# A change to a kernel

A Trainium2 kernel in raw Bass. Each change is traced through the code before it is run; then its result is given, and at the end why.

## The inputs

From the reference program:

~~~python
D_MODEL = 1024
BATCH = 1
SEQ = 1024
DEPTH = 2
DEC_BATCH = 8
DEC_SEQ = 1
PAST_LEN = 2048
PAGE_SIZE = 128
N_MIXERS = 2
N_MLA_LAYERS = (DEPTH + N_MIXERS - 1) // N_MIXERS
N_SWA_LAYERS = DEPTH // N_MIXERS
NORM_EPS = 1e-6
NEG_INF = -1e30
MLA_HEADS = 16
Q_LORA = 512
KV_LORA = 256
QK_NOPE = 128
QK_ROPE = 64
V_HEAD = 128
ROPE_THETA = 10000.0
MLA_QBLOCK = 128
MLA_WIDTH = MLA_HEADS * V_HEAD
MLA_IN = Q_LORA + KV_LORA + QK_ROPE + MLA_WIDTH
MLA_SCALE = 1.0 / math.sqrt(QK_NOPE + QK_ROPE)
SWA_HEADS = 16
SWA_KV_HEADS = 4
SWA_GROUP = SWA_HEADS // SWA_KV_HEADS
SWA_HEAD_DIM = 64
WINDOW = 128
SWA_Q = SWA_HEADS * SWA_HEAD_DIM
SWA_KV = SWA_KV_HEADS * SWA_HEAD_DIM
SWA_IN = 2 * SWA_Q + 2 * SWA_KV
SWA_SCALE = 1.0 / math.sqrt(SWA_HEAD_DIM)
kernel_name = 'hybrid_mla_swa_sink_decoder_step'
_drawn_inputs = setup_inputs
def setup_inputs(seed: int = 0) -> dict:
    key = jax.random.key(seed)
    ks = jax.random.split(key, 24)
    n_pages = PAST_LEN // PAGE_SIZE
    n_used = DEC_BATCH * n_pages
    n_phys = (5 * n_used + 3) // 4
    swa_buf = min(WINDOW, PAST_LEN)
    def nrm(k, shape, scale=1.0):
        return jax.random.normal(k, shape, jnp.float32) * scale
    def gain(k, shape):
        return 1.0 + 0.05 * jax.random.normal(k, shape, jnp.float32)
    perm = jax.random.permutation(ks[0], n_phys)
    page_table = perm[:n_used].reshape(DEC_BATCH, n_pages).astype(jnp.int32)
    return {
        'x_prompt': nrm(ks[1], (BATCH, SEQ, D_MODEL)),
        'x_sample': nrm(ks[2], (DEC_BATCH, DEC_SEQ, D_MODEL)),
        'cache_ckv': nrm(ks[3], (N_MLA_LAYERS, n_phys, PAGE_SIZE, KV_LORA)),
        'cache_kpe': nrm(ks[4], (N_MLA_LAYERS, n_phys, PAGE_SIZE, QK_ROPE)),
        'state_swa_k': nrm(ks[5], (N_SWA_LAYERS, DEC_BATCH, swa_buf, SWA_KV_HEADS, SWA_HEAD_DIM)),
        'state_swa_v': nrm(ks[6], (N_SWA_LAYERS, DEC_BATCH, swa_buf, SWA_KV_HEADS, SWA_HEAD_DIM)),
        'page_table': page_table,
        'pre_norm': gain(ks[7], (DEPTH, D_MODEL)),
        'post_norm': gain(ks[8], (DEPTH, D_MODEL)),
        'mla_w_in': nrm(ks[9], (N_MLA_LAYERS, D_MODEL, MLA_IN), D_MODEL ** -0.5),
        'mla_q_norm': gain(ks[10], (N_MLA_LAYERS, Q_LORA)),
        'mla_w_qb': nrm(ks[11], (N_MLA_LAYERS, Q_LORA, MLA_HEADS, QK_NOPE + QK_ROPE), Q_LORA ** -0.5),
        'mla_kv_norm': gain(ks[12], (N_MLA_LAYERS, KV_LORA)),
        'mla_w_uk': nrm(ks[13], (N_MLA_LAYERS, KV_LORA, MLA_HEADS, QK_NOPE), KV_LORA ** -0.5),
        'mla_w_uv': nrm(ks[14], (N_MLA_LAYERS, KV_LORA, MLA_HEADS, V_HEAD), KV_LORA ** -0.5),
        'mla_w_o': nrm(ks[15], (N_MLA_LAYERS, MLA_WIDTH, D_MODEL), MLA_WIDTH ** -0.5),
        'swa_w_in': nrm(ks[16], (N_SWA_LAYERS, D_MODEL, SWA_IN), D_MODEL ** -0.5),
        'swa_sinks': nrm(ks[17], (N_SWA_LAYERS, SWA_HEADS)),
        'swa_w_o': nrm(ks[18], (N_SWA_LAYERS, SWA_Q, D_MODEL), SWA_Q ** -0.5),
    }
def setup_inputs(seed=0):
    import zlib
    import numpy as np
    out = dict(_drawn_inputs(seed))
    spreads = {}
    factors = {}
    for name, (base, spread) in spreads.items():
        noise = np.random.default_rng([zlib.crc32(name.encode()), seed]).standard_normal(out[name].shape)
        drawn = base * np.exp(spread * noise) if base else spread * noise
        out[name] = __import__('jax').numpy.asarray(drawn.astype(out[name].dtype))
    for name, factor in factors.items():
        out[name] = (out[name] * factor).astype(out[name].dtype)
    return out
~~~

## The kernel

This version passes the check below. Parts that the changes do not touch are left out, as marked.

~~~python
from contextlib import ExitStack
import concourse.bass as bass
from concourse import mybir
P = 128
D = 1024
SEQ, DEC = 1024, 8
TOK = SEQ + DEC
NT = SEQ // P
KT = D // P
CH = TOK // 3
H = 16
QL, KVL, ROPE, NOPE = 512, 256, 64, 128
PAST, PAGE = 2048, 128
NPG = PAST // PAGE
# ... lines 15 to 19 left out
PGW = KVL + ROPE
# ... lines 21 to 26 left out
R32 = mybir.dt.float32r
# ... lines 28 to 31 left out
ds = bass.ds
def ge(eng, sem, value):
    if not isinstance(value, int) or value > 0:
        eng.wait_ge(sem, value)
def pairs(eng, n, body):
    body(0)
    if n > 1:
        with eng.Fori(1, n) as i:
            body(i)
# ... lines 41 to 69 left out
def job_matmuls(nc, w, slot, ps, bank, xh, xl, k0, start, stop):
    for k in range(KT):
        first, last = start and k == 0, stop and k == KT - 1
# ... lines 73 to 82 left out
def phase_mla_in(nc, a, g):
    ps = g.ps
    with ExitStack() as st:
        def sb(name, shape, dt=F32):
            return st.enter_context(nc.sbuf_tensor(name, shape, dt))
        def sem(name):
            return st.enter_context(nc.semaphore(name))
# ... lines 90 to 98 left out
        stat = sb("a_stat", [P, 2, 3])
        consts_in, consts_made = sem("a_consts_in"), sem("a_consts_made")
        x_in = [sem(f"a_x_in{u}") for u in range(2)]
        squared, rooted, inverted, scaled = sem("a_squared"), sem("a_rooted"), sem("a_inverted"), sem("a_scaled")
# ... lines 103 to 142 left out
        def _(act):
# ... lines 144 to 191 left out
            for c in range(6):
                ge(act, ss_done, c + 1)
                width = QL if c < 3 else KVL
# ... lines 195 to 332 left out
N_PT = sum(m + 1 for m in range(GRP))
N_BEFORE = [sum(k + 1 for k in range(m)) for m in range(GRP)]
def pt_bank(m, c):
    return 4 + (N_BEFORE[m] + c) % 2
def phase_mla_heads(nc, a, g):
    ps = g.ps
    with ExitStack() as st:
        def sb(name, shape, dt=F32):
            return st.enter_context(nc.sbuf_tensor(name, shape, dt))
        def sem(name):
            return st.enter_context(nc.semaphore(name))
# ... lines 344 to 351 left out
        prob = sb("b_prob", [P, 2, SEQ])
        pth, ptl = sb("b_pth", [P, NT * 2 * P], R32), sb("b_ptl", [P, NT * 2 * P], R32)
        ov, oh, ol = sb("b_ov", [P, 2, 2 * P]), sb("b_oh", [P, 2, 2 * P], R32), sb("b_ol", [P, 2, 2 * P], R32)
        stat = sb("b_stat", [P, 2, 4])
# ... lines 356 to 363 left out
        scored, maxed, exped, inverted, normed = (sem("b_scored"), sem("b_maxed"), sem("b_exped"),
                                                  sem("b_inverted"), sem("b_normed"))
        turned, pt_hi, pt_lo = sem("b_turned"), sem("b_pt_hi"), sem("b_pt_lo")
        mixed, gated, o_hi, o_lo = sem("b_mixed"), sem("b_gated"), sem("b_o_hi"), sem("b_o_lo")
# ... lines 368 to 388 left out
        def _(sp):
# ... lines 390 to 398 left out
            def body(i):
                for u in range(2):
                    load_gate(2 * i + u, u)
                    load(2 * i + u + 2)
# ... lines 403 to 407 left out
        def _(pool):
# ... lines 409 to 416 left out
            def cut_output(h, m):
# ... lines 418 to 420 left out
                nc.gpsimd.tensor_tensor(oh[:, v, :], ov[:, v, :], g.ones[:, 0:1].to_broadcast([P, 2 * P]),
                                        ALU.mult).then_inc(o_hi, 1)
# ... lines 423 to 443 left out
        def _(act):
            ge(act, mask_in, 16)
            nc.scalar.activation(maskr[:], mask[:], ACT.Copy).then_inc(mask_ok, 1)
            def project(h, u, j):
                what, c = PJ[j]
                n = N_PJ * h + j
                cols = slice(c * CH, (c + 1) * CH)
                if what == "qn":
                    ge(act, pj_done, n + 1)
                    if c == 2:
                        nc.scalar.activation(g.qs_nope[:, ds(h, 1), :].rearrange("p a n -> p (a n)"),
                                             ps[:, 7, CH - DEC:CH], ACT.Copy, scale=MLA_SCALE).then_inc(kept, 1)
                    nc.scalar.activation(qh[:, u, cols], ps[:, 7, 0:CH], ACT.Copy, scale=MLA_SCALE).then_inc(pj_hi, 1)
                elif what == "qr":
                    ge(act, pj_rot, 3 * h + c + 1)
                    nc.scalar.activation(qr[0:ROPE, u, cols], rot[:, 2, :], ACT.Copy, scale=MLA_SCALE).then_inc(pj_hi, 1)
                    if c == 2:
                        nc.scalar.activation(g.qs_rope[:, ds(h, 1), :].rearrange("p a n -> p (a n)"),
                                             rot[:, 2, CH - DEC:CH], ACT.Copy, scale=MLA_SCALE).then_inc(kept, 1)
# ... lines 463 to 466 left out
            def attend(h, u, what, m):
                if what == "score":
# ... lines 469 to 471 left out
                    nc.scalar.activation(prob[:, r, 0:keys],
                                         ps[:, 2 * r:2 * r + 2, :].rearrange("p b n -> p (b n)")[:, 0:keys],
                                         ACT.Exp, bias=stat[:, r, 0:1], accum_out=stat[:, r, 1:2]).then_inc(exped, 1)
                elif what == "turn":
                    ge(act, mixed, GRP * h + m)
                    for c in range(m + 1):
                        cols, n = (512 if c < m else 384), N_PT * h + N_BEFORE[m] + c
                        ge(act, turned, n + 1)
                        nc.scalar.activation(pth[:, c * 512:c * 512 + cols], ps[:, pt_bank(m, c), 0:cols], ACT.Copy).then_inc(pt_hi, 1)
            for j in range(N_PJ):
                project(0, 0, j)
            def body(i):
                for u in range(2):
                    h = 2 * i + u
                    head_steps(lambda what, m: attend(h, u, what, m), lambda j: project(h + 1, 1 - u, j))
            pairs(act, H // 2, body)
        @block.vector
        def _(dve):
            def project(h, u, j):
                what, c = PJ[j]
                n = N_PJ * h + j
                cols = slice(c * CH, (c + 1) * CH)
# ... lines 494 to 498 left out
                elif what == "qr":
                    ge(dve, pj_done, n + 1)
                    ge(dve, kept, 2 * h)
                    nc.vector.tensor_tensor(rot[:, 0, :], ps[0:ROPE, 7, 0:CH], g.cs[0:ROPE, cols], ALU.mult).then_inc(pj_mul, 1)
                    nc.vector.tensor_tensor(rot[:, 1, :], ps[ROPE:P, 7, 0:CH], g.cs[ROPE:P, cols], ALU.mult).then_inc(pj_mul, 1)
# ... lines 504 to 514 left out
            def norm(h, m):
                n, r, keys = Q_TILES * h + m, m % 2, (m + 1) * P
                ge(dve, exped, n + 1)
                nc.vector.reciprocal(stat[:, r, 2:3], stat[:, r, 1:2]).then_inc(inverted, 1)
                ge(dve, inverted, n + 1)
                nc.vector.tensor_scalar(prob[:, r, 0:keys], prob[:, r, 0:keys], stat[:, r, 2:3], None,
                                        ALU.mult).then_inc(normed, 1)
            def attend(i, u, what, m):
                h = 2 * i + u
                if what == "score":
                    n, r, keys = Q_TILES * h + m, m % 2, (m + 1) * P
                    ge(dve, scored, n + 1)
                    nc.vector.tensor_reduce(stat[:, r, 0:1],
                                            ps[:, 2 * r:2 * r + 2, :].rearrange("p b n -> p (b n)")[:, 0:keys],
                                            AX.X, ALU.max, negate=True).then_inc(maxed, 1)
# ... lines 530 to 532 left out
                elif what == "turn":
                    for c in range(m + 1):
                        cols, n = (512 if c < m else 384), N_PT * h + N_BEFORE[m] + c
# ... lines 536 to 539 left out
                else:
# ... lines 541 to 544 left out
                    nc.vector.tensor_tensor(ov[:, m % 2, :], ps[:, 6, 0:2 * P], gate[:, u, m * 2 * P:(m + 1) * 2 * P],
                                            ALU.mult).then_inc(gated, 1)
            for j in range(N_PJ):
                project(0, 0, j)
            def body(i):
                for u in range(2):
                    h = 2 * i + u
                    head_steps(lambda what, m: attend(i, u, what, m), lambda j: project(h + 1, 1 - u, j))
            pairs(dve, H // 2, body)
        @block.tensor
        def _(pe):
            def project(h, u, j):
# ... lines 557 to 573 left out
                else:
                    for t in range(4):
                        for k in range(2):
                            o = QW + 2 * P + k * P
                            cols = slice((4 * c + t) * P, (4 * c + t + 1) * P)
# ... lines 579 to 582 left out
            def attend(h, u, what, m):
# ... lines 584 to 601 left out
                elif what == "turn":
                    ge(pe, normed, Q_TILES * h + 2 * m + 2)
                    for c in range(m + 1):
                        n, bank = N_PT * h + N_BEFORE[m] + c, pt_bank(m, c)
                        ge(pe, pt_lo, n - 1)
                        for b in range(2):
                            for q in range(2):
# ... lines 609 to 611 left out
                                mm = nc.tensor.transpose(ps[:, bank, col:col + P],
                                                         prob[:, q, (2 * c + b) * P:(2 * c + b + 1) * P], g.ident[:])
                        mm.then_inc(turned, 1)
                else:
# ... lines 616 to 618 left out
                        ge(pe, pj_ready, N_PJ * (h + 1))
                    for k in range(2 * m + 2):
                        wide = 2 * P if k < 2 * m + 1 else P
                        col, v = k * 2 * P, slice(k * P, (k + 1) * P)
                        for x, (vt, pt) in enumerate(((vh, pth), (vh, ptl), (vl, pth))):
                            mm = nc.tensor.matmul(ps[:, 6, 2 * P - wide:2 * P], vt[:, u, v], pt[:, col:col + wide],
                                                  start=k == 0 and x == 0, stop=k == 2 * m + 1 and x == 2)
                    mm.then_inc(mixed, 1)
            ge(pe, mask_ok, 1)
            for j in range(N_PJ):
                project(0, 0, j)
            def body(i):
                for u in range(2):
# ... lines 632 to 637 stand in the diff
    with ExitStack() as st:
        def sb(name, shape, dt=F32):
# ... lines 640 to 710 stand in the diff
            ge(act, q_made, 1)
            for c in range(2):
                nc.scalar.activation(q_lat[:, c].rearrange("p b h -> p h b"),
                                     ps[:, 0, c * P:(c + 1) * P].rearrange("p (h b) -> p h b", b=DEC),
# ... lines 715 to 721 stand in the diff
                nc.scalar.activation(q_b[0:ROPE, u, 2, :], q_rot[:, ds(b, 1), :].rearrange("p a h -> p (a h)"),
                                     ACT.Copy).then_inc(b_copied, 1)
                nc.scalar.activation(k_b[:, u, 0:2], g.ckv_s[:, 0:2, ds(b, 1)].rearrange("p c a -> p (c a)"),
                                     ACT.Copy).then_inc(b_copied, 1)
                nc.scalar.activation(k_b[0:ROPE, u, 2:3], g.ckv_s[0:ROPE, 2, ds(b, 1)], ACT.Copy).then_inc(b_copied, 1)
                for c in range(4):
                    n, v = 4 * b + c, c % 2
# ... lines 729 to 751 stand in the diff
                    ge(dve, s_done, 5 * b + c - 1 if c > 1 else 5 * b - 3 + c)
# ... lines 753 to 805 stand in the diff
                    ge(pe, t_lat, n + 1)
                    ge(pe, t_rot, n + 1)
                    ge(pe, s_read, 5 * b + c)
                    if c == 0:
                        ge(pe, b_copied, 4 * (b + 1))
                    nc.tensor.matmul(ps[r, 6, :], q_b[:, u, 0, :], turned[:, v, 0, :], start=True, stop=False)
                    nc.tensor.matmul(ps[r, 6, :], q_b[:, u, 1, :], turned[:, v, 1, :], start=False, stop=False)
                    nc.tensor.matmul(ps[r, 6, :], q_b[0:ROPE, u, 2, :], turned[0:ROPE, v, 2, :], start=False,
                                     stop=True).then_inc(s_done, 1)
                turn(0)
                turn(1)
                score(0)
                turn(2)
                score(1)
                turn(3)
# ... lines 821 to 857 stand in the diff
        w = Weights(nc, st, tag)
        read = st.enter_context(nc.semaphore(f"{tag}_read"))
        block = st.enter_context(nc.Block())
        @block.sync
        def _(sp):
            load_weights(nc, sp, w, a["w_tiles"], base, KT * halves)
        @block.gpsimd
        def _(pool):
            split_weights(nc, pool, w, g.ones, KT * halves)
        @block.scalar
        def _(act):
            def body(i):
                for u in range(2):
                    ge(act, w.used, halves * (2 * i + u + 1))
                    nc.scalar.activation(g.mt[:, ds(2 * i + u, 1), :].rearrange("p a (c n) -> p (a c) n", c=3),
                                         psum3(ps, u), ACT.Copy).then_inc(read, 1)
            pairs(act, KT // 2, body)
        @block.tensor
        def _(pe):
            def body(i):
                for u in range(2):
                    j = 2 * i + u
                    ge(pe, read, j - 1)
                    for s in range(halves):
                        slot = s if halves == 2 else u
                        ge(pe, w.split, halves * j + s + 1)
                        job_matmuls(nc, w, slot, ps, 3 * u, xh, xl, s * KT, s == 0, s == halves - 1).then_inc(w.used, 1)
            pairs(pe, KT // 2, body)
def phase_norms(nc, a, g, layer):
    ps, tag = g.ps, f"n{layer}"
    more = layer == 0
    with ExitStack() as st:
        def sb(name, shape, dt=F32):
            return st.enter_context(nc.sbuf_tensor(f"{tag}_{name}", shape, dt))
        def sem(name):
            return st.enter_context(nc.semaphore(f"{tag}_{name}"))
# ... lines 894 to 896 left out
        stat, stat2 = sb("stat", [P, 2, 3]), sb("stat2", [P, 2, 3])
        post_in, negated = sem("post_in"), sem("negated")
        res_in = [sem(f"res_in{u}") for u in range(2)]
        turned, squared, rooted, inverted, normed, summed = (sem("turned"), sem("squared"), sem("rooted"),
                                                             sem("inverted"), sem("normed"), sem("summed"))
# ... lines 902 to 927 left out
        if more:
            @block.gpsimd
            def _(pool):
                def body(i, u, rows):
                    t = 2 * i + u
                    ge(pool, x_hi, t + 1)
                    nc.gpsimd.tensor_tensor(g.xl[:, :, ds(t * P, rows)],
                                            x_g[:, u, :].rearrange("p (k n) -> p k n", k=KT)[:, :, 0:rows],
                                            g.xh[:, :, ds(t * P, rows)].bitcast(F32), ALU.subtract).then_inc(x_lo, 1)
                tiles(pool, body)
        @block.scalar
        def _(act):
# ... lines 940 to 947 left out
            def body(i, u, rows):
                t = 2 * i + u
                ge(act, turned, t + 1)
                nc.scalar.activation(junk[0:rows, :].rearrange("p (b n) -> p b n", b=2), ps[0:rows, 2 * u:2 * u + 2, :],
                                     ACT.Square, accum_out=stat[0:rows, u, 0:1]).then_inc(squared, 1)
                ge(act, squared, t + 1)
                ge(act, inverted, t - 1)
                nc.scalar.activation(stat[0:rows, u, 1:2], stat[0:rows, u, 0:1], ACT.Sqrt, scale=1.0 / D,
                                     bias=g.eps[0:rows]).then_inc(rooted, 1)
                store(i, u, rows)
                if more:
                    nc.scalar.activation(junk[0:rows], h1[0:rows, u, :], ACT.Square,
                                         accum_out=stat2[0:rows, u, 0:1]).then_inc(squared2, 1)
                    ge(act, squared2, t + 1)
                    ge(act, inverted2, t - 1)
                    nc.scalar.activation(stat2[0:rows, u, 1:2], stat2[0:rows, u, 0:1], ACT.Sqrt, scale=1.0 / D,
                                         bias=g.eps[0:rows]).then_inc(rooted2, 1)
                    ge(act, gained, t + 1)
                    nc.scalar.activation(g.xh[:, :, ds(t * P, rows)],
                                         x_g[:, u, :].rearrange("p (k n) -> p k n", k=KT)[:, :, 0:rows],
                                         ACT.Copy).then_inc(x_hi, 1)
# ... lines 969 to 972 left out
        def _(dve):
            ge(dve, post_in, 32 if more else 16)
            if more:
                nc.vector.tensor_scalar(g.nsinks[:], g.sinks[:], -1.0, None, ALU.mult).then_inc(negated, 1)
            def body(i, u, rows):
                t = 2 * i + u
                ge(dve, rooted, t + 1)
                nc.vector.reciprocal(stat[0:rows, u, 2:3], stat[0:rows, u, 1:2]).then_inc(inverted, 1)
                ge(dve, inverted, t + 1)
                nc.vector.scalar_tensor_tensor(out=y[0:rows, u, :].rearrange("p (b n) -> p b n", b=2),
                                               in0=ps[0:rows, 2 * u:2 * u + 2, :], scalar=stat[0:rows, u, 2:3],
                                               in1=post[0:rows].rearrange("p (b n) -> p b n", b=2),
                                               op0=ALU.mult, op1=ALU.mult).then_inc(normed, 1)
                ge(dve, normed, t + 1)
                ge(dve, res_in[u], 16 * (i + 1))
                ge(dve, stored[u], 16 * i)
                nc.vector.tensor_tensor(h1[0:rows, u, :], y[0:rows, u, :], res[0:rows, u, :], ALU.add).then_inc(summed, 1)
                if more:
                    ge(dve, rooted2, t + 1)
                    nc.vector.reciprocal(stat2[0:rows, u, 2:3], stat2[0:rows, u, 1:2]).then_inc(inverted2, 1)
                    ge(dve, inverted2, t + 1)
                    ge(dve, turned2, t - 1)
                    nc.vector.tensor_scalar(x_s[0:rows, u, :], h1[0:rows, u, :], stat2[0:rows, u, 2:3], None,
                                            ALU.mult).then_inc(scaled, 1)
                    ge(dve, turned2, t + 1)
                    ge(dve, x_lo, t - 1)
                    nc.vector.tensor_tensor(x_g[:, u, :].rearrange("p (k n) -> p k n", k=KT)[:, :, 0:rows],
                                            ps[:, 4 + 2 * u:6 + 2 * u, :].rearrange("p b (k n) -> p (b k) n", k=4)[:, :, 0:rows],
                                            g.gains[:, KT:2 * KT].unsqueeze(2).to_broadcast([P, KT, rows]),
                                            ALU.mult).then_inc(gained, 1)
# ... lines 1003 to 1024 left out
def phase_swa_in(nc, a, g):
    ps = g.ps
    NQ = 8
    with ExitStack() as st:
        def sb(name, shape, dt=F32):
            return st.enter_context(nc.sbuf_tensor(name, shape, dt))
        def sem(name):
            return st.enter_context(nc.semaphore(name))
# ... lines 1033 to 1047 left out
        def _(act):
            def query(i):
                for u in range(2):
# ... lines 1051 to 1053 left out
                    nc.scalar.activation(g.q_s[:, ds(j, 1), :].rearrange("p a n -> p (a n)"),
                                         ps[:, 3 * u + 2, CH - DEC:CH], ACT.Copy, scale=SWA_SCALE).then_inc(kept, 1)
                    nc.scalar.activation(chunks(q_h[:, u, :]), psum3(ps, u), ACT.Copy, scale=SWA_SCALE).then_inc(hi, 1)
# ... lines 1057 to 1115 left out
def phase_swa_attention(nc, a, g):
    ps = g.ps
# ... lines 1118 to 1120 left out
    with ExitStack() as st:
        def sb(name, shape, dt=F32):
            return st.enter_context(nc.sbuf_tensor(name, shape, dt))
        def sem(name):
            return st.enter_context(nc.semaphore(name))
# ... lines 1126 to 1130 left out
        prob = sb("s_prob", [P, 2, D])
# ... lines 1132 to 1134 left out
        stat = sb("s_stat", [P, 2, 4, 4])
# ... lines 1136 to 1141 left out
        scored, maxed, sunk, exped = sem("s_scored"), sem("s_maxed"), sem("s_sunk"), sem("s_exped")
        summed, inverted, normed = sem("s_summed"), sem("s_inverted"), sem("s_normed")
        turned, pt_hi, pt_lo, mixed, gated = (sem("s_turned"), sem("s_pt_hi"), sem("s_pt_lo"), sem("s_mixed"), sem("s_gated"))
# ... lines 1145 to 1228 left out
        def _(dve):
# ... lines 1230 to 1243 left out
            def tail(r, n):
                gp, ab, half = UNITS[n]
                unit, v, b = NU * r + n, n % 2, ab * 64
                ge(dve, pt_hi, unit + 1)
                nc.vector.tensor_tensor(ptl[:].rearrange("p (b n) -> p b n", b=2), ps[:, 4:6, :],
                                        pth[:].rearrange("p (b n) -> p b n", b=2).bitcast(F32), ALU.subtract).then_inc(pt_lo, 1)
                ge(dve, mixed, unit + 1)
                if ab == 0 and half == 0:
                    ge(dve, y_lo, 2 * r + gp - 1)
                nc.vector.tensor_tensor(ov[b:b + 64, gp, half * 512:(half + 1) * 512], ps[b:b + 64, 6 + v, :],
                                        gate[b:b + 64, gp, half * 512:(half + 1) * 512], ALU.mult).then_inc(gated, 1)
# ... lines 1255 to 1279 left out
        def _(pe):
# ... lines 1281 to 1316 left out
            def turn_and_mix(r, n):
# ... lines 1318 to 1334 left out
                mm.then_inc(mixed, 1)
# ... lines 1336 to 1342 left out
def phase_swa_samples(nc, a, g):
    ps = g.ps
    with ExitStack() as st:
        def sb(name, shape, dt=F32):
            return st.enter_context(nc.sbuf_tensor(name, shape, dt))
        def sem(name):
            return st.enter_context(nc.semaphore(name))
        ks, vs = sb("t_ks", [P, DEC, 256]), sb("t_vs", [P, DEC, 256])
        kst = sb("t_kst", [P, DEC, 2, P])
        sc_t, sc, pt = sb("t_sc_t", [P, P]), sb("t_sc", [P, P]), sb("t_pt", [P, P])
        bias = sb("t_bias", [P, P])
        sink = sb("t_sink", [P, 1])
        stat = sb("t_stat", [P, 6])
# ... lines 1356 to 1359 left out
        chain, exped, p_turned, p_copied, mixed, gated, y_hi, y_lo = (sem(n) for n in (
# ... lines 1361 to 1376 left out
        def _(act):
# ... lines 1378 to 1387 left out
            nc.scalar.activation(stat[:, 2:3], stat[:, 0:1], ACT.Exp, bias=sink[:]).then_inc(exped, 1)
            ge(act, p_turned, 1)
            nc.scalar.activation(pt[:], ps[:, 6, 0:P], ACT.Copy).then_inc(p_copied, 1)
            ge(act, gated, 2)
            nc.scalar.activation(g.xh[:, :, SEQ:TOK], ov[:], ACT.Copy).then_inc(y_hi, 1)
        @block.vector
        def _(dve):
# ... lines 1395 to 1398 left out
            nc.vector.tensor_reduce(stat[:, 5:6], sc[:], AX.X, ALU.max, negate=True).then_inc(chain, 1)
            ge(dve, chain, 1)
            nc.vector.tensor_scalar(stat[:, 4:5], sink[:], -1.0, None, ALU.mult).then_inc(biased, 1)
            ge(dve, biased, 2)
            nc.vector.tensor_tensor(stat[:, 0:1], stat[:, 5:6], stat[:, 4:5], ALU.min).then_inc(chain, 1)
            ge(dve, exped, 1)
            nc.vector.tensor_tensor(stat[:, 1:2], stat[:, 1:2], stat[:, 2:3], ALU.add).then_inc(chain, 1)
            ge(dve, chain, 3)
            nc.vector.reciprocal(stat[:, 3:4], stat[:, 1:2]).then_inc(chain, 1)
            ge(dve, chain, 4)
            nc.vector.tensor_scalar(sc[:], sc[:], stat[:, 3:4], None, ALU.mult).then_inc(chain, 1)
            ge(dve, mixed, 1)
            for ab in range(2):
                r = slice(ab * 64, ab * 64 + 64)
                nc.vector.tensor_tensor(ov[r], ps[r, 7, 0:P].rearrange("p (b q e) -> p q b e", b=DEC, e=2)[:, :, :, ab],
                                        g.sgate_s[r], ALU.mult).then_inc(gated, 1)
            ge(dve, y_hi, 1)
            nc.vector.tensor_tensor(g.xl[:, :, SEQ:TOK], ov[:], g.xh[:, :, SEQ:TOK].bitcast(F32), ALU.subtract).then_inc(y_lo, 1)
        @block.tensor
        def _(pe):
# ... lines 1419 to 1433 left out
            pe.drain().then_inc(scored, 1)
            ge(pe, s_copied, 2)
            nc.tensor.transpose(ps[:, 0, 0:P], sc_t[:], g.ident[:]).then_inc(s_turned, 1)
            ge(pe, chain, 5)
            nc.tensor.transpose(ps[:, 6, 0:P], sc[:], g.ident[:]).then_inc(p_turned, 1)
# ... lines 1439 to 1444 left out
            mm.then_inc(mixed, 1)
# ... lines 1446 to 1452 left out
def program(nc, a):
    g = Globals()
    with ExitStack() as ctx:
        g.o_out = [ctx.enter_context(nc.semaphore(f"o_out{u}")) for u in range(2)]
        g.xo_in = ctx.enter_context(nc.semaphore("xo_in"))
        first_sem = min(nc.free_semaphores)
        def sb(st, name, shape, dt=F32):
            return st.enter_context(nc.sbuf_tensor(name, shape, dt))
        def scratch(name, shape, dt=F32):
            return nc.dram_tensor(name, shape, dt, kind="Internal").ap()
        g.ps = ctx.enter_context(nc.psum_tensor("ps", [P, 8, 512], F32))
        g.gate_dram = scratch("gate_scratch", [H, P, SEQ])
        g.oh_dram, g.ol_dram = scratch("oh_scratch", [H, P, SEQ]), scratch("ol_scratch", [H, P, SEQ])
        g.h1_dram = scratch("h1_scratch", [TOK, D])
# ... lines 1467 to 1469 left out
        g.ident, g.identr, g.ones = sb(ctx, "ident", [P, P]), sb(ctx, "identr", [P, P], R32), sb(ctx, "ones", [P, P])
        g.eps = sb(ctx, "eps", [P, 1])
        g.gains = sb(ctx, "gains", [P, 22])
        with ExitStack() as layer:
            g.gate_s = sb(layer, "gate_s", [P, H, DEC])
            g.qs_nope = sb(layer, "qs_nope", [P, H + 1, DEC])
            g.qs_rope = sb(layer, "qs_rope", [ROPE, H + 1, DEC])
            g.ckv_s = sb(layer, "ckv_s", [P, 3, DEC])
            with ExitStack() as st:
                g.cs = sb(st, "cs", [P, TOK])
                over = nc.sbuf_base
                g.cqh, g.cql = sb(st, "cqh", [P, 4, TOK], R32), sb(st, "cql", [P, 4, TOK], R32)
                g.cq_alias = nc.alloc_sbuf_tensor_at("cq_alias", [P, 8 * TOK], F32, offset=over)
                g.ckvh, g.ckvl = sb(st, "ckvh", [P, 2, SEQ], R32), sb(st, "ckvl", [P, 2, SEQ], R32)
                g.krh = sb(st, "krh", [P, SEQ], R32)
                g.krl = sb(st, "krl", [ROPE, SEQ], R32)
                phase_mla_in(nc, a, g)
# ... lines 1487 to 1494 stand in the diff
            g.k_h, g.k_l = sb(layer, "k_h", [P, 2, P + SEQ], R32), sb(layer, "k_l", [P, 2, P + SEQ], R32)
            g.kT, g.vT = sb(layer, "kT", [P, 2, TOK]), sb(layer, "vT", [P, 2, TOK])
            g.q_s, g.sgate_s = sb(layer, "q_s", [P, 8, DEC]), sb(layer, "sgate_s", [P, 8, DEC])
            g.sinks, g.nsinks = sb(layer, "sinks", [P, H]), sb(layer, "nsinks", [P, H])
            g.xh, g.xl = sb(layer, "xh", [P, KT, TOK], R32), sb(layer, "xl", [P, KT, TOK], R32)
            phase_norms(nc, a, g, 0)
            phase_swa_in(nc, a, g)
            phase_swa_attention(nc, a, g)
            phase_swa_samples(nc, a, g)
            phase_out(nc, a, g, "h", B_SO, g.xh, g.xl, 1)
            phase_norms(nc, a, g, 1)
_OUTS = [("y_prompt", (1, SEQ, D)), ("y_sample", (DEC, 1, D)), ("new_ckv_prompt", (1, 1, SEQ, KVL)),
         ("new_kpe_prompt", (1, 1, SEQ, ROPE)), ("new_ckv_sample", (1, DEC, 1, KVL)),
         ("new_kpe_sample", (1, DEC, 1, ROPE)), ("new_swa_k_prompt", (1, 1, P, 4, 64)),
         ("new_swa_v_prompt", (1, 1, P, 4, 64)), ("new_swa_k_sample", (1, DEC, P, 4, 64)),
         ("new_swa_v_sample", (1, DEC, P, 4, 64))]
def layouts(np, x):
    def tiles(w):
        rows, cols = w.shape
        return w.reshape(rows // D, KT, P, cols // P, P).transpose(3, 0, 2, 1, 4).reshape(-1, P, D)
# ... lines 1515 to 1521 left out
    cols = (heads[:, None] * 64 + np.arange(64)[None, :]).reshape(-1)
# ... lines 1523 to 1575 left out
~~~

## The check

Each version is built for the chip and then run in the instruction-level simulator with its race detector on. The run must end, and the outputs must be finite and agree with the reference within bounds. A version can fail by a data race, a semaphore race, a deadlock, NaN or inf, wrong values, a read of memory that it has not written, or a refusal by the build. The simulator fills memory that was never written with NaN and refuses most reads of bytes that still belong to an earlier tile.

## Change 1, to the kernel above

~~~diff
--- before.py
+++ after.py
@@ -632,6 +632,8 @@
                     h = 2 * i + u
                     head_steps(lambda what, m: attend(h, u, what, m), lambda j: project(h + 1, 1 - u, j))
             pairs(pe, H // 2, body)
+SLOTS = 4
+SELF = (NPG + 1) * H
 def phase_mla_samples(nc, a, g):
     ps = g.ps
     SW = PAST + 1
@@ -640,71 +642,70 @@
             return st.enter_context(nc.sbuf_tensor(name, shape, dt))
         def sem(name):
             return st.enter_context(nc.semaphore(name))
+        over = nc.sbuf_base
+        pages = sb("c_pages", [P, SLOTS, NPG, PGW])
+        xo_l = nc.alloc_sbuf_tensor_at("c_xo_l", [P, H, TOK], R32, offset=over)
         table = sb("c_table", [1, DEC * NPG], I32)
-        pages = sb("c_pages", [P, 2, NPG, PGW])
         turned = sb("c_turned", [P, 2, 3, 512])
         prob = sb("c_prob", [48, SW + 3])
         pt = sb("c_pt", [P, (NPG + 1) * H])
-        wk = sb("c_wk", [P, 2, KVL])
+        wk = sb("c_wk", [P, H, KVL])
         q_lat = sb("c_q_lat", [P, 2, DEC, H])
         q_rot = sb("c_q_rot", [ROPE, DEC, H])
         q_b, k_b = sb("c_q_b", [P, 2, 3, H]), sb("c_k_b", [P, 2, 3])
-        o_lat = sb("c_o_lat", [P, DEC, 2, H])
+        o_rows = sb("c_o_rows", [48, DEC // 2, KVL])
+        o_lat = sb("c_o_lat", [P, DEC // 2, 2, 3, H])
         o_s = sb("c_o_s", [P, H, DEC])
         stat = sb("c_stat", [48, 4])
-        new_row = sb("c_new_row", [1, 2, KVL])
+        new_row = sb("c_new_row", [1, SLOTS, KVL])
         table_in, xo_in = sem("c_table_in"), g.xo_in
-        page_in = [sem(f"c_page_in{u}") for u in range(2)]
-        wk_in = [sem(f"c_wk_in{u}") for u in range(2)]
-        wk_used = sem("c_wk_used")
+        page_in = [sem(f"c_page_in{s}") for s in range(SLOTS)]
+        wk_in = sem("c_wk_in")
+        cleared, rows_turned, lat_kept = sem("c_cleared"), sem("c_rows_turned"), sem("c_lat_kept")
         q_made, q_kept = sem("c_q_made"), sem("c_q_kept")
         b_copied = sem("c_b_copied")
         t_done, t_lat, t_rot = sem("c_t_done"), sem("c_t_lat"), sem("c_t_rot")
         s_done, s_read = sem("c_s_done"), sem("c_s_read")
-        maxed, exped, inverted, normed = sem("c_maxed"), sem("c_exped"), sem("c_inverted"), sem("c_normed")
+        maxed, exped, inverted = sem("c_maxed"), sem("c_exped"), sem("c_inverted")
         p_turned, p_copied, mixed, o_kept, tail_begun = (sem("c_p_turned"), sem("c_p_copied"), sem("c_mixed"),
                                                        sem("c_o_kept"), sem("c_tail_begun"))
         out_made, out_gated, out_hi, out_lo = sem("c_out_made"), sem("c_out_gated"), sem("c_out_hi"), sem("c_out_lo")
         block = st.enter_context(nc.Block())
         def order(eng, lead, tail):
-            lead(0, 0, 0)
-            def body(i):
-                lead(i, 2 * i + 1, 1)
-                tail(i, 2 * i, 0)
-                lead(i + 1, 2 * i + 2, 0)
-                tail(i, 2 * i + 1, 1)
-            pairs(eng, DEC // 2 - 1, body)
-            last = DEC // 2 - 1
-            lead(last, DEC - 1, 1)
-            tail(last, DEC - 2, 0)
-            tail(last, DEC - 1, 1)
+            def body(j):
+                lead(j, SLOTS * j, 0)
+                for s in range(1, SLOTS):
+                    lead(j, SLOTS * j + s, s)
+                    tail(j, SLOTS * j + s - 1, s - 1)
+                tail(j, SLOTS * j + SLOTS - 1, SLOTS - 1)
+            pairs(eng, DEC // SLOTS, body)
         @block.sync
         def _(sp):
             nc.sync.dma_start(table[:], a["page_table"].rearrange("(o b) n -> o (b n)", o=1)).then_inc(table_in, 16)
-            def load_wk(name, n, h):
-                ge(sp, wk_used, n - 1)
-                nc.sync.dma_start(wk[:, n % 2, :], a[name][h]).then_inc(wk_in[n % 2], 16)
-            for h in range(H):
-                load_wk("w_uk_turned", h, h)
+            nc.sync.dma_start(wk[:], a["w_uk_turned"].rearrange("h p k -> p h k")).then_inc(wk_in, 16)
             ge(sp, table_in, 16)
-            def load_pages(b, u):
-                ge(sp, mixed, b - 1)
-                nc.sync.dma_start(new_row[:, u, :], a["new_ckv_sample"][0, ds(b, 1), 0, :]).then_inc(page_in[u], 16)
+            def load_pages(b, s):
+                ge(sp, mixed, b - SLOTS + 1)
+                nc.sync.dma_start(new_row[:, s, :], a["new_ckv_sample"][0, ds(b, 1), 0, :]).then_inc(page_in[s], 16)
                 for n in range(NPG):
                     page = nc.sync.value_load(table[0:1, ds(b * NPG + n, 1)], min_val=0,
                                               max_val=a["cache_ckv"].shape[1] - 1)
-                    nc.sync.dma_start(pages[:, u, n, 0:KVL], a["cache_ckv"][0, ds(page, 1)].rearrange("a p c -> (a p) c")
-                                      ).then_inc(page_in[u], 16)
-                    nc.sync.dma_start(pages[:, u, n, KVL:PGW], a["cache_kpe"][0, ds(page, 1)].rearrange("a p c -> (a p) c")
-                                      ).then_inc(page_in[u], 16)
-            pairs(sp, DEC // 2, lambda i: [load_pages(2 * i + u, u) for u in range(2)])
-            for h in range(H):
-                load_wk("w_uv_heads", H + h, h)
+                    nc.sync.dma_start(pages[:, s, n, 0:KVL], a["cache_ckv"][0, ds(page, 1)].rearrange("a p c -> (a p) c")
+                                      ).then_inc(page_in[s], 16)
+                    nc.sync.dma_start(pages[:, s, n, KVL:PGW], a["cache_kpe"][0, ds(page, 1)].rearrange("a p c -> (a p) c")
+                                      ).then_inc(page_in[s], 16)
+            pairs(sp, DEC // SLOTS, lambda j: [load_pages(SLOTS * j + s, s) for s in range(SLOTS)])
+            ge(sp, q_made, 1)
+            nc.sync.dma_start(wk[:], a["w_uv_heads"].rearrange("h p k -> p h k")).then_inc(wk_in, 16)
         @block.gpsimd
         def _(pool):
+            nc.gpsimd.memset(o_rows[:], 0.0).then_inc(cleared, 1)
+            ge(pool, page_in[SLOTS - 1], 16 * (2 * NPG + 1))
             for h in range(H):
                 nc.gpsimd.dma_start(g.xo_h[:, h, 0:SEQ].bitcast(F32), g.oh_dram[h]).then_inc(xo_in, 16)
-                nc.gpsimd.dma_start(g.xo_l[:, h, 0:SEQ].bitcast(F32), g.ol_dram[h]).then_inc(xo_in, 16)
+            for h in range(H):
+                ge(pool, mixed, DEC - SLOTS + 1 + ((h + 1) * TOK - 1) // (NPG * PGW))
+                nc.gpsimd.dma_start(xo_l[:, h, 0:SEQ].bitcast(F32), g.ol_dram[h]).then_inc(xo_in, 16)
             ge(pool, xo_in, 16 * 2 * H)
         @block.scalar
         def _(act):
@@ -715,7 +716,8 @@
                                      ACT.Copy).then_inc(q_kept, 1)
             nc.scalar.activation(q_rot[:].rearrange("p b h -> p h b"), g.qs_rope[:, 0:H, :], ACT.Copy).then_inc(q_kept, 1)
             ge(act, q_kept, 3)
-            def lead(i, b, u):
+            def lead(j, b, s):
+                u = s % 2
                 ge(act, s_done, 5 * (b - 1))
                 nc.scalar.activation(q_b[:, u, 0:2, :], q_lat[:, :, ds(b, 1), :].rearrange("p c a h -> p c (a h)"),
                                      ACT.Copy).then_inc(b_copied, 1)
@@ -729,23 +731,35 @@
                     ge(act, t_done, n + 1)
                     ge(act, s_done, 5 * b + c - 1 if c > 1 else 5 * b - 3 + c)
                     nc.scalar.activation(turned[:, v, 0:2, :], ps[:, 3 * v:3 * v + 2, :], ACT.Copy).then_inc(t_lat, 1)
-            def tail(i, b, u):
+                    if c == 1 and s > 0:
+                        softmax(b - 1, 1 - u)
+            def softmax(b, u):
                 r = slice(32 * u, 32 * u + H)
                 ge(act, maxed, b + 1)
                 nc.scalar.activation(prob[r, 0:SW], prob[r, 0:SW], ACT.Exp, bias=stat[r, 0:1],
                                      accum_out=stat[r, 1:2]).then_inc(exped, 1)
+            def tail(j, b, s):
+                r = slice(32 * (s % 2), 32 * (s % 2) + H)
+                if s == SLOTS - 1:
+                    softmax(b, s % 2)
                 ge(act, p_turned, b + 1)
-                nc.scalar.activation(pt[:, 0:NPG * H], ps[:, 7, H:(NPG + 1) * H], ACT.Copy).then_inc(p_copied, 1)
-                nc.scalar.activation(pt[0:1, NPG * H:], ps[0:1, 7, (NPG + 1) * H:(NPG + 2) * H], ACT.Copy).then_inc(p_copied, 1)
+                nc.scalar.activation(pt[:, 0:NPG * H], ps[:, 7, 0:NPG * H], ACT.Copy).then_inc(p_copied, 1)
+                nc.scalar.activation(pt[0:1, NPG * H:], ps[0:1, 7, NPG * H:(NPG + 1) * H], ACT.Copy).then_inc(p_copied, 1)
+                ge(act, cleared, 1)
+                ge(act, inverted, b + 1)
                 ge(act, mixed, b + 1)
-                nc.scalar.activation(o_lat[:, ds(b, 1), :, :].rearrange("p a c h -> p (a c h)"),
-                                     ps[:, 7, 0:2 * H], ACT.Copy).then_inc(o_kept, 1)
+                nc.scalar.activation(o_rows[r, ds(SLOTS // 2 * j + s // 2, 1), :].rearrange("p a k -> p (a k)"),
+                                     ps[r, 7, KVL:2 * KVL], ACT.Copy, scale=stat[r, 2:3]).then_inc(o_kept, 1)
             order(act, lead, tail)
+            ge(act, rows_turned, 1)
+            nc.scalar.activation(o_lat[:].rearrange("p i c v h -> p (i c v h)"), ps[:, 1, 0:DEC * 48],
+                                 ACT.Copy).then_inc(lat_kept, 1)
             ge(act, out_gated, 1)
             nc.scalar.activation(g.xo_h[:, :, SEQ:TOK], o_s[:], ACT.Copy).then_inc(out_hi, 1)
         @block.vector
         def _(dve):
-            def lead(i, b, u):
+            def lead(j, b, s):
+                u = s % 2
                 for c in range(4):
                     n, v = 4 * b + c, c % 2
                     ge(dve, t_done, n + 1)
@@ -753,53 +767,64 @@
                     nc.vector.tensor_copy(turned[0:ROPE, v, 2, :], ps[0:ROPE, 3 * v + 2, :]).then_inc(t_rot, 1)
                     if c > 0:
                         scores(b, u, c - 1)
+                    if c == 0 and s > 0:
+                        greatest(b - 1, 1 - u)
+                    if c == 2 and s > 0:
+                        invert(b - 1, 1 - u)
                 scores(b, u, 3)
                 ge(dve, s_done, 5 * b + 5)
-                nc.vector.tensor_copy(prob[32 * u:32 * u + H, PAST:SW], ps[32 * u:32 * u + H, 7, 0:1]).then_inc(s_read, 1)
+                nc.vector.tensor_copy(prob[32 * u:32 * u + H, PAST:SW], ps[32 * u:32 * u + H, 7, SELF:SELF + 1]).then_inc(s_read, 1)
             def scores(b, u, c):
                 ge(dve, s_done, 5 * b + c + 1)
                 if c == 0:
                     ge(dve, p_turned, b - 1)
                 nc.vector.tensor_copy(prob[32 * u:32 * u + H, c * 512:(c + 1) * 512],
                                       ps[32 * u:32 * u + H, 6, :]).then_inc(s_read, 1)
-            def tail(i, b, u):
+            def greatest(b, u):
                 r = slice(32 * u, 32 * u + H)
                 ge(dve, s_read, 5 * (b + 1))
+                ge(dve, exped, b - 1)
                 nc.vector.tensor_reduce(stat[r, 0:1], prob[r, 0:SW], AX.X, ALU.max, negate=True).then_inc(maxed, 1)
+            def invert(b, u):
+                r = slice(32 * u, 32 * u + H)
                 ge(dve, exped, b + 1)
+                ge(dve, o_kept, b - 1)
                 nc.vector.reciprocal(stat[r, 2:3], stat[r, 1:2]).then_inc(inverted, 1)
-                ge(dve, inverted, b + 1)
-                nc.vector.tensor_scalar(prob[r, 0:SW], prob[r, 0:SW], stat[r, 2:3], None, ALU.mult).then_inc(normed, 1)
+            def tail(j, b, s):
+                if s == SLOTS - 1:
+                    greatest(b, s % 2)
+                    invert(b, s % 2)
             order(dve, lead, tail)
             ge(dve, out_made, 1)
             nc.vector.tensor_tensor(o_s[:], ps[:, 0, 0:P].rearrange("p (h b) -> p h b", b=DEC), g.gate_s[:],
                                     ALU.mult).then_inc(out_gated, 1)
             ge(dve, out_hi, 1)
-            nc.vector.tensor_tensor(g.xo_l[:, :, SEQ:TOK], o_s[:], g.xo_h[:, :, SEQ:TOK].bitcast(F32),
+            ge(dve, mixed, DEC)
+            nc.vector.tensor_tensor(xo_l[:, :, SEQ:TOK], o_s[:], g.xo_h[:, :, SEQ:TOK].bitcast(F32),
                                     ALU.subtract).then_inc(out_lo, 1)
         @block.tensor
         def _(pe):
+            ge(pe, wk_in, 16)
             for h in range(H):
-                ge(pe, wk_in[h % 2], 16 * (h // 2 + 1))
                 for c in range(2):
-                    mm = nc.tensor.matmul(ps[:, 0, c * P + h * DEC:c * P + (h + 1) * DEC], wk[:, h % 2, c * P:(c + 1) * P],
+                    mm = nc.tensor.matmul(ps[:, 0, c * P + h * DEC:c * P + (h + 1) * DEC], wk[:, h, c * P:(c + 1) * P],
                                           g.qs_nope[:, h, :], start=True, stop=True)
-                mm.then_inc(wk_used, 1)
-            pe.drain().then_inc(q_made, 1)
+            mm.then_inc(q_made, 1)
             ge(pe, q_kept, 3)
-            def lead(i, b, u):
+            def lead(j, b, s):
+                u = s % 2
                 r = slice(32 * u, 32 * u + H)
                 def turn(c):
                     n, v = 4 * b + c, c % 2
                     ge(pe, t_lat, n - 1)
                     ge(pe, t_rot, n - 1)
                     if c == 0:
-                        ge(pe, page_in[u], 16 * (2 * NPG + 1) * (i + 1))
+                        ge(pe, page_in[s], 16 * (2 * NPG + 1) * (j + 1))
                     for k in range(4):
                         for f in range(3):
                             width = P if f < 2 else ROPE
                             mm = nc.tensor.transpose(ps[0:width, 3 * v + f, k * P:(k + 1) * P],
-                                                     pages[:, u, 4 * c + k, f * P:f * P + width], g.ident[:])
+                                                     pages[:, s, 4 * c + k, f * P:f * P + width], g.ident[:])
                     mm.then_inc(t_done, 1)
                 def score(c):
                     n, v = 4 * b + c, c % 2
@@ -821,37 +846,38 @@
                 score(2)
                 score(3)
                 ge(pe, o_kept, b - 1)
-                nc.tensor.matmul(ps[r, 7, 0:1], q_b[:, u, 0, :], k_b[:, u, 0:1], start=True, stop=False)
-                nc.tensor.matmul(ps[r, 7, 0:1], q_b[:, u, 1, :], k_b[:, u, 1:2], start=False, stop=False)
-                nc.tensor.matmul(ps[r, 7, 0:1], q_b[0:ROPE, u, 2, :], k_b[0:ROPE, u, 2:3], start=False,
+                nc.tensor.matmul(ps[r, 7, SELF:SELF + 1], q_b[:, u, 0, :], k_b[:, u, 0:1], start=True, stop=False)
+                nc.tensor.matmul(ps[r, 7, SELF:SELF + 1], q_b[:, u, 1, :], k_b[:, u, 1:2], start=False, stop=False)
+                nc.tensor.matmul(ps[r, 7, SELF:SELF + 1], q_b[0:ROPE, u, 2, :], k_b[0:ROPE, u, 2:3], start=False,
                                  stop=True).then_inc(s_done, 1)
-            def tail(i, b, u):
-                r = slice(32 * u, 32 * u + H)
-                ge(pe, normed, b + 1)
+            def tail(j, b, s):
+                r = slice(32 * (s % 2), 32 * (s % 2) + H)
+                ge(pe, exped, b + 1)
+                ge(pe, o_kept, b)
                 pe.sem_inc(tail_begun, 1)
                 for n in range(NPG):
-                    nc.tensor.transpose(ps[:, 7, (n + 1) * H:(n + 2) * H], prob[r, n * PAGE:(n + 1) * PAGE], g.ident[r, r])
-                nc.tensor.transpose(ps[0:1, 7, (NPG + 1) * H:(NPG + 2) * H], prob[r, PAST:SW],
-                                    g.ident[r, r]).then_inc(p_turned, 1)
+                    nc.tensor.transpose(ps[:, 7, n * H:(n + 1) * H], prob[r, n * PAGE:(n + 1) * PAGE], g.ident[r, r])
+                nc.tensor.transpose(ps[0:1, 7, NPG * H:(NPG + 1) * H], prob[r, PAST:SW], g.ident[r, r]).then_inc(p_turned, 1)
                 ge(pe, p_copied, 2 * (b + 1))
-                for c in range(2):
-                    cols = slice(c * P, (c + 1) * P)
-                    for n in range(NPG):
-                        nc.tensor.matmul(ps[:, 7, c * H:(c + 1) * H], pages[:, u, n, cols], pt[:, n * H:(n + 1) * H],
-                                         start=n == 0, stop=False)
-                    mm = nc.tensor.matmul(ps[:, 7, c * H:(c + 1) * H], new_row[:, u, cols], pt[0:1, NPG * H:],
-                                          start=False, stop=True)
-                mm.then_inc(mixed, 1)
+                for n in range(NPG):
+                    nc.tensor.matmul(ps[r, 7, KVL:2 * KVL], pt[:, n * H:(n + 1) * H], pages[:, s, n, 0:KVL],
+                                     start=n == 0, stop=False)
+                nc.tensor.matmul(ps[r, 7, KVL:2 * KVL], pt[0:1, NPG * H:], new_row[:, s, :], start=False,
+                                 stop=True).then_inc(mixed, 1)
             order(pe, lead, tail)
             ge(pe, o_kept, DEC)
+            for i in range(DEC // 2):
+                for c in range(2):
+                    n = 2 * i + c
+                    mm = nc.tensor.transpose(ps[:, 1, n * 48:(n + 1) * 48], o_rows[:, i, c * P:(c + 1) * P], g.ident[0:48, 0:48])
+            mm.then_inc(rows_turned, 1)
+            ge(pe, lat_kept, 1)
+            ge(pe, wk_in, 32)
             for h in range(H):
-                n = H + h
-                ge(pe, wk_in[n % 2], 16 * (n // 2 + 1))
                 for c in range(2):
-                    mm = nc.tensor.matmul(ps[:, 0, h * DEC:(h + 1) * DEC], wk[:, n % 2, c * P:(c + 1) * P],
-                                          o_lat[:, :, c, h], start=c == 0, stop=c == 1)
-                mm.then_inc(wk_used, 1)
-            pe.drain().then_inc(out_made, 1)
+                    mm = nc.tensor.matmul(ps[:, 0, h * DEC:(h + 1) * DEC], wk[:, h, c * P:(c + 1) * P],
+                                          o_lat[:, :, c, 0:3:2, h], start=c == 0, stop=c == 1)
+            mm.then_inc(out_made, 1)
 def phase_out(nc, a, g, tag, base, xh, xl, halves):
     ps = g.ps
     with ExitStack() as st:
@@ -1487,8 +1513,9 @@
                 phase_mla_heads(nc, a, g)
             g.mt = nc.alloc_sbuf_tensor_at("mt", [P, KT, TOK], F32, offset=(nc.sbuf_usable_end - KT * TOK * 4) // 64 * 64)
             with ExitStack() as st:
-                g.xo_h, g.xo_l = sb(st, "xo_h", [P, H, TOK], R32), sb(st, "xo_l", [P, H, TOK], R32)
+                g.xo_h = sb(st, "xo_h", [P, H, TOK], R32)
                 phase_mla_samples(nc, a, g)
+                g.xo_l = sb(st, "xo_l", [P, H, TOK], R32)
                 phase_out(nc, a, g, "d", B_MO, g.xo_h, g.xo_l, 2)
         clear_semaphores(nc, first_sem)
         with ExitStack() as layer:
~~~

### Trace

1. The hunks, in order.
- `SLOTS = 4`, `SELF = 17*16 = 272`.
- Allocations: `pages` [P,4,16,320]; `c_xo_l` placed at `over`, on top of `pages`; `wk` holds 16 heads; new `o_rows`; reshaped `o_lat`, `new_row`; new `cleared`, `rows_turned`, `lat_kept`; `normed` and `wk_used` removed; new `order`; SP loads; Pool memset and delayed `xo_l` DMAs.
- ScalarE `lead` takes `s`; `softmax(b-1)` moves into `lead` at `c == 1`; `tail` reads bank 7 at 0:272 and 256:512; `o_lat` comes from bank 1.
- VectorE: `greatest` and `invert` move into `lead`; the self score is read at column 272; the normalising multiply goes.
- TensorE: `q_made` on the last matmul; `tail` waits `exped`, `o_kept`; the mix writes `ps[r, 7, 256:512]`; final transposes into bank 1.
- `program`: `g.xo_l` is allocated after `phase_mla_samples`.

2. Space per partition. `xo_h` 66048, `pages` 81920, `wk` 16384, `turned` 12288, `prob` 8208, `o_rows` 4096, `new_row` 4096, the other phase tensors 5608, the printed globals 3324: 201972 bytes against about 212992. Lines 1467 to 1469 are left out. The margin is about 11 KB. `c_xo_l` is 66048 bytes and lies inside `pages`.

3. Order of work. Each engine runs lead 0, lead 1, tail 0, lead 2, tail 1, lead 3, tail 2, tail 3, then the same for samples 4 to 7. Can the moved steps deadlock? VectorE lead 1 runs `greatest(0)` at c=0, needing `s_read` 5, its own earlier work. ScalarE lead 1 runs `softmax(0)` at c=1, needing `maxed` 1. `invert(0)` at c=2 needs `exped` 1. `invert(2)` in lead 3 needs `o_kept` 1, from ScalarE tail 0, which precedes lead 2. For s=3, `tail` does `greatest`, `softmax`, `invert` after tail 2. SP's load of sample 4 needs `mixed` 1, of sample 7 `mixed` 4. Every wait has an earlier producer, so no cycle forms.

4. `wk`. The second load follows `ge(sp, q_made, 1)`, and `q_made` rides on the last of the 32 matmuls. The Trainium skill, "TensorE: Matmul & The Clock Gate", states that matmuls start and end in program order, so that increment covers all readers. `wk_in` 16 is waited before `q_made`, so 16 and 32 each have one meaning.

5. Pool. `page_in[3]` 528 is 33 DMAs of 16. The second round on slot 3 needs `mixed` 4, which follows TensorE's own wait for 528; only the first round can produce that value. Do the `xo_l` DMAs overwrite live pages? A slot is 5120 floats. h=0: 1031//5120 = 0, wait `mixed` 5, slot 0's last user being sample 4. h=4: 5159//5120 = 1, wait 6. h=15: 16511//5120 = 3, wait 8. Each wait covers the highest slot touched. VectorE's write of columns `SEQ:TOK` stands behind `ge(dve, mixed, DEC)`. Closed by those waits.

6. `stat` and `prob`. `greatest(b)` rewrites `stat[r, 0:1]` after `exped` b-1, the Exp of sample b-2. `invert(b)` rewrites `stat[r, 2:3]` after `o_kept` b-1. `prob` rows are refilled after `p_turned` b-1. The transposes read `prob` after `exped` b+1. Scaling by `stat[r, 2:3]` at the `o_rows` copy replaces the removed multiply, row for head, and waits `inverted` b+1.

7. Bank 7, same addresses. Column 272 lies inside 256:512. The self score of b+2 shares rows with the mix of b and waits `o_kept` b+1. The mix of b overwrites b's own self score, read before `exped` b+1. `ps[0:1, 7, 256:272]` of tail b waits `o_kept` b. The mix waits `p_copied` 2(b+1). Address overlaps are all ordered.

8. Bank 7, same bank. What went away with `normed`? Before, `ge(pe, normed, b + 1)` came from VectorE's `tail(b)`, placed after VectorE's lead b+1 and its self-score copy. Now TensorE's tail has only `ge(pe, exped, b + 1)` and `ge(pe, o_kept, b)` ahead of its transposes. Trip b=0: lead 1 ends with the matmul into `ps[32:48, 7, 272:273]`, taking `s_done` to 10. VectorE passes `ge(dve, s_done, 5 * b + 5)` and copies from `ps[32:48, 7, 272:273]`, taking `s_read` to 10. TensorE enters tail 0: `exped` 1 was raised at c=1 of ScalarE's lead 1, behind `maxed` 1 from c=0 of VectorE's lead 1, well before that copy; `o_kept` 0 is skipped. The sixteen `nc.tensor.transpose(ps[:, 7, n * H:(n + 1) * H], ...)` start at once and write all 128 partitions, 32 to 63 among them. No line makes TensorE wait for `s_read` 10 here; `tail_begun` is incremented and no printed line waits on it. The Trainium skill, "PSUM — Partial Sum Buffer", states that two engines on one bank and quadrant collide even at disjoint columns. Both accesses are released by the same matmul. The pair recurs at tails 1, 2, 4, 5, 6: for tail 1, `o_kept` 1 comes from ScalarE tail 0, before lead 2. ScalarE's `pt` copy of bank 7 is likewise unordered against VectorE's copy. This is an unordered TensorE write against a VectorE read in bank 7.

9. Tail of the phase. `o_rows` rows 16:32 are zeroed by the memset, ordered through `cleared` and `o_kept`. Slot index `2*j + s//2` with rows by parity gives b = 2i+v. Eight transposes of 48 columns fill `ps[:, 1, 0:384]`, matching `o_lat`'s 4·2·3·16. `0:3:2` picks v=0 and 2, rows 0:16 and 32:48, in sample order. The out groups in bank 0 open and close one head at a time. Whether a Copy takes a per-partition `scale` at build time, the Trainium skill does not say beyond allowing pointer scales for ACTIVATE.

10. `g.xo_l`. After the phase's stack closes, `sb(st, "xo_l", ...)` follows `xo_h` and should land at `over`. All writes went to `c_xo_l`. `phase_out` hands `xl` to `job_matmuls`, and no printed line writes the tensor named `xo_l`. The body of `job_matmuls` is left out. Its first read is of bytes last written under an earlier tensor, which the simulator refuses; this comes only after the samples phase ends.

11. Weighing. Two faults stand. The bank 7 pair of step 8 is unordered on every schedule and first arises at tail 0 of `phase_mla_samples`. The read of `xo_l` under a new name in step 10 comes later, in `phase_out`. The forecast is a PSUM bank conflict reported as a data race, with the stale-tile read as the failure should the first go unreported.

Verdict before the run: it fails with a data race (chance of passing: 10 in 100).

### Result

The version failed with a data race.

~~~text
PsumBankConflict: PSUM bank conflict (core 0): DVE READ(ps) and the earlier PE WRITE(ps) both use PSUM bank 7, partitions 32-63, and nothing orders them: the earlier instruction is PE instruction #6815 and engine DVE is only synchronized with PE instructions through #6799.
Prior Instruction I-7794 :  PE Matmult out=[dt.float32@ps_set+3824:[[4096, 128], [1, 16]]] in=[dt.float32@ident_set:[[128, 16], [1, 16]], dt.float32@c_prob_set+1920:[[2052, 16], [1, 128]]] start_tensor_calc=True stop_tensor_calc=True is_transpose=True tile_size=(32, 128) tile_position=(0, 0) 
Current Instruction I-7385 : DVE TensorCopy wait:S[c_s_done]>=10 out=[dt.float32@c_prob_set+67712:[[2052, 16], [1, 1]]] in=[dt.float32@ps_set+134928:[[4096, 16], [1, 1]]]  update:S[c_s_read]++1
~~~

## Why change 1 failed

Another version passed the same check. Against the failing version:

~~~diff
--- before.py
+++ after.py
@@ -642,9 +642,8 @@
             return st.enter_context(nc.sbuf_tensor(name, shape, dt))
         def sem(name):
             return st.enter_context(nc.semaphore(name))
-        over = nc.sbuf_base
+        xo_l = g.xo_l
         pages = sb("c_pages", [P, SLOTS, NPG, PGW])
-        xo_l = nc.alloc_sbuf_tensor_at("c_xo_l", [P, H, TOK], R32, offset=over)
         table = sb("c_table", [1, DEC * NPG], I32)
         turned = sb("c_turned", [P, 2, 3, 512])
         prob = sb("c_prob", [48, SW + 3])
@@ -845,7 +844,7 @@
                 turn(3)
                 score(2)
                 score(3)
-                ge(pe, o_kept, b - 1)
+                ge(pe, o_kept, b - 1 if s else b)
                 nc.tensor.matmul(ps[r, 7, SELF:SELF + 1], q_b[:, u, 0, :], k_b[:, u, 0:1], start=True, stop=False)
                 nc.tensor.matmul(ps[r, 7, SELF:SELF + 1], q_b[:, u, 1, :], k_b[:, u, 1:2], start=False, stop=False)
                 nc.tensor.matmul(ps[r, 7, SELF:SELF + 1], q_b[0:ROPE, u, 2, :], k_b[0:ROPE, u, 2:3], start=False,
@@ -854,6 +853,7 @@
                 r = slice(32 * (s % 2), 32 * (s % 2) + H)
                 ge(pe, exped, b + 1)
                 ge(pe, o_kept, b)
+                ge(pe, s_read, 5 * (b + 2) if s < SLOTS - 1 else 5 * (b + 1))
                 pe.sem_inc(tail_begun, 1)
                 for n in range(NPG):
                     nc.tensor.transpose(ps[:, 7, n * H:(n + 1) * H], prob[r, n * PAGE:(n + 1) * PAGE], g.ident[r, r])
@@ -1514,8 +1514,9 @@
             g.mt = nc.alloc_sbuf_tensor_at("mt", [P, KT, TOK], F32, offset=(nc.sbuf_usable_end - KT * TOK * 4) // 64 * 64)
             with ExitStack() as st:
                 g.xo_h = sb(st, "xo_h", [P, H, TOK], R32)
+                g.xo_l = nc.alloc_sbuf_tensor_at("xo_l", [P, H, TOK], R32, offset=nc.sbuf_base)
                 phase_mla_samples(nc, a, g)
-                g.xo_l = sb(st, "xo_l", [P, H, TOK], R32)
+                sb(st, "xo_l_room", [P, H, TOK])
                 phase_out(nc, a, g, "d", B_MO, g.xo_h, g.xo_l, 2)
         clear_semaphores(nc, first_sem)
         with ExitStack() as layer:
~~~

The message names the last of tail 0's sixteen page transposes, `nc.tensor.transpose(ps[:, 7, n * H:(n + 1) * H], ...)` at n=15: column 240 (3824 = 7·512 + 240), 128 partitions. Its partner is VectorE's `tensor_copy` from `ps[32 * u:32 * u + H, 7, SELF:SELF + 1]` for sample 1: 134928 = 32·4096 + 7·512 + 272, behind `s_done` ≥ 10.

The self-score matmul of lead 1 raises `s_done` to 10 and frees that copy. TensorE goes straight into tail 0, whose first waits, `exped` 1 and `o_kept` 0, were met earlier. In the passing kernel `ge(pe, normed, b + 1)` protected the pair, because VectorE raised `normed` after its reads in lead b+1. The change removed it.

The rule comes from the message and from the Trainium skill, "PSUM — Partial Sum Buffer", which agree: two engines on one bank and quadrant collide even at disjoint columns. A chip would be harmed too: an error status and possibly a wrong score.

The cure is `ge(pe, s_read, 5 * (b + 2) if s < SLOTS - 1 else 5 * (b + 1))`, which holds tail 0 until `s_read` is 10. A second changed wait, `ge(pe, o_kept, b - 1 if s else b)`, makes lead 4's self-score write (rows 0:16) wait for ScalarE's `o_rows` read of sample 3 (rows 32:48). The two lie in different quadrants, so the rule does not call for it, and no run shows that it was needed.

The trace in hindsight. Step 8 decided it and named the exact pair: the tail 0 transposes against the copy from `ps[32:48, 7, 272:273]`, with the lost `normed` wait. 

The trace does not mention one other bank 7 pair: lead 4's self score (rows 0:16) waits `o_kept` 3, which does not cover ScalarE's read for sample 3 (s=3, rows 32:48); TensorE's wait for `b_copied` 20 in lead 4's `score(0)` does, since ScalarE makes those copies after that read. That read is also in another quadrant, so by the skill's rule the pair does not collide either way; the repair orders it regardless.

Step 10 rested on left-out lines (`job_matmuls`) and a guessed address. Its fault is not run; the passing version does not have it, since one tensor `xo_l` is both written and read. The run settles the space sum and the pointer `scale` doubt of step 9.

To carry over. When a change deletes an instruction and its semaphore, list every access that the wait on it ordered indirectly, and recheck each PSUM access by bank and 32-partition quadrant, not by column.
